# A change to a kernel

A Trainium2 kernel in raw Bass. Each change is traced through the code before it is run; then its result is given, and at the end why.

## The inputs

From the reference program:

~~~python
D_MODEL = 1024
BATCH = 1
SEQ = 256
DEPTH = 1
SB_HEADS = 8
SB_HEAD_DIM = 64
SB_WIDTH = SB_HEADS * SB_HEAD_DIM
SB_BLOCK = 128
GLA_HEADS = 4
GLA_DK = 64
GLA_DV = 128
GLA_KW = GLA_HEADS * GLA_DK
GLA_VW = GLA_HEADS * GLA_DV
GLA_RANK = 16
GLA_TAU = 16.0
GLA_CHUNK = 64
D_FF = 2816
CONV_WIDTH = 3
EPS = 1e-6
IN_SIZES = (SB_WIDTH, SB_WIDTH, SB_WIDTH,
            GLA_KW, GLA_KW, GLA_VW, GLA_VW,
            GLA_RANK,
            D_MODEL, D_MODEL)
IN_TOTAL = sum(IN_SIZES)
D_POOL = D_MODEL // 2
POOL_WINDOWS = (2, 4, 8, 16)
N_POOL_GROUPS = len(POOL_WINDOWS)
POOL_GROUP_DIM = D_POOL // N_POOL_GROUPS
V_HEAD_DIM = 64
N_HEADS = (D_MODEL // 2) // V_HEAD_DIM
D_ATTN = N_HEADS * V_HEAD_DIM
D_MIX = D_POOL + D_ATTN
QK_NOPE_DIM = 64
QK_ROPE_DIM = 32
QK_DIM = QK_NOPE_DIM + QK_ROPE_DIM
Q_LORA_RANK = D_MODEL // 4
KV_LORA_RANK = D_MODEL // 8
ROPE_THETA = 10000.0
Q_BLOCK = 128
D_IN_PROJ = D_POOL + Q_LORA_RANK + KV_LORA_RANK + QK_ROPE_DIM
N_EXPERTS = 32
def setup_inputs(seed=0):
    out = dict(first_inputs(seed))
    for name, value in second_inputs(seed + 1).items():
        if name != "x":
            out[name + "_2"] = value
    return out
def setup_inputs(seed=0):
    import zlib
    import numpy as np
    out = dict(_drawn_inputs(seed))
    spreads = {}
    factors = {'b_gate': 2.955, 'conv_b': 3.005, 'b_gate_up_2': 8.0, 'b_down_2': 8.0, 'b_router_2': 3.091}
    for name, (base, spread) in spreads.items():
        noise = np.random.default_rng([zlib.crc32(name.encode()), seed]).standard_normal(out[name].shape)
        drawn = base * np.exp(spread * noise) if base else spread * noise
        out[name] = __import__('jax').numpy.asarray(drawn.astype(out[name].dtype))
    for name, factor in factors.items():
        out[name] = (out[name] * factor).astype(out[name].dtype)
    return out
~~~

## The kernel

This version passes the check below. Parts that the changes do not touch are left out, as marked.

~~~python
from contextlib import ExitStack
import numpy as np
import concourse.bass as bass
from concourse import mybir
from concourse.alu_op_type import AluOpType as ALU
F32 = mybir.dt.float32
F32R = mybir.dt.float32r
I32 = mybir.dt.int32
U32 = mybir.dt.uint32
ACT = mybir.ActivationFunctionType
X = mybir.AxisListType.X
P = 128
T = 256
NB = T // P
D = 1024
KT = D // P
# ... lines 17 to 27 left out
E, TOPK, FE = 32, 4, 1024
SWIGLU_ALPHA, SWIGLU_LIMIT = 1.702, 7.0
SLOTS = 64
OVER = (T * TOPK) // (SLOTS + 1)
JOBS = E + OVER + 1
RING = 6
CW = 2048
GU, DN = 8, 4
PAIRS = GU // 2
# ... lines 37 to 67 left out
class Results:
    def __init__(self, order, s, banks, first=0):
        self.at = {name: n for n, (name, _) in enumerate(order)}
        self.order, self.s, self.banks, self.first = order, s, banks, first
    def bank(self, name):
        return self.banks[(self.first + self.at[name]) % 8]
    def filled(self, name):
        return self.s.filled, self.at[name] + 1
    def drained(self, name):
        n = self.at[name]
        who = self.order[n][1]
        return drained_sem(self.s, who), sum(w == who for _, w in self.order[: n + 1])
    def room(self, name):
        n = self.at[name]
# ... lines 82 to 93 left out
def spread(ap, n):
    shape = [int(x) for x in ap.shape]
    return ap.unsqueeze(len(shape)).to_broadcast(shape + [n])
# ... lines 97 to 135 left out
        self.nc, self.w, self.s, self.t, self.out, self.banks = nc, w, s, t, out, banks
# ... lines 137 to 141 left out
def build(nc, w, out):
    with ExitStack() as ctx:
        s = Semaphores(lambda name: ctx.enter_context(nc.semaphore(name)))
        banks = [ctx.enter_context(nc.psum_tensor(f"bank{n}", [P, 512], F32)) for n in range(8)]
        def into(stack):
            def new(name, shape, dtype=F32):
                return stack.enter_context(nc.sbuf_tensor(name, [P, *shape], dtype))
# ... lines 149 to 154 left out
        t.h_n = t.x_n
# ... lines 156 to 181 left out
def pair_slot(g, pair):
    n, ring = (2 * pair, g.t.ring) if 2 * pair < RING else (2 * pair - RING, g.t.ring_b)
    return ring[:, n:n + 2, :].rearrange("p c n -> p (c n)")
def nth(m, o, per, add):
    return o * per + add if m is None else m * per + (o * per + add)
def expert_landed(g, e, slot):
    before = g.n_moe // RING if slot < RING else 0
# ... lines 189 to 192 left out
def sync_program(g, sp):
# ... lines 194 to 206 left out
    def load_ffn(i, kind, turns=0, i0=0):
        n = ffn_chunk(g, kind, i0)
        dst = t.ring[:, n % RING, :].rearrange("p (k m) -> p k m", k=2 if kind == "o" else KT)
        if kind == "o":
            src = ffn_out[:, bass.ds(i * 2, 2), :]
        else:
            src = ffn_in[:, :, bass.ds(i * 256 + (D_FF if kind == "g" else 0), 256)]
# ... lines 214 to 240 left out
    gate_up = w["w_gate_up_2"].rearrange("e (c p i) n -> e c p (i n)", p=P, i=2)
    down = w["w_down_2"].rearrange("e (h p i) n -> e h p (i n)", h=2, p=P)
    def load_gu(e, pair):
        sp.dma_start(pair_slot(g, pair), gate_up[e, pair]).then_inc(s.job_landed(2 * pair), 16)
    def load_down(e, h):
        sp.dma_start(pair_slot(g, PAIRS + h), down[e, h]).then_inc(s.job_landed(GU + 2 * h), 16)
# ... lines 247 to 257 left out
    with sp.Fori(0, E - 1) as m:
        last = sp.value_load(t.job_last[0:1, bass.ds(m, 1)], min_val=0, max_val=E + OVER - 1)
        for pair in range(PAIRS):
            if pair < PAIRS - 1:
                sp.wait_ge(s.gu_used, last * (PAIRS - 1) + (pair + 1))
            else:
                sp.wait_ge(s.gu_full, last * 4 + 4)
            load_gu(m + 1, pair)
# ... lines 266 to 276 left out
def gpsimd_program(g, pool):
    s, t = g.s, g.t
    step = Steps(pool, s.pool_step)
    def triangle(ap, op, sign, fill, n=P):
        step(pool.affine_select(out=ap, in_=ap, compare_op=op, fill=fill, base=0, pattern=[[sign, n]],
                                channel_multiplier=-sign))
# ... lines 283 to 311 left out
    pool.tensor_tensor(t.gain2[:], vec(t, "norm_end", 0, KT), vec(t, "attn_norm", 0, KT), ALU.mult).then_inc(s.gains, 1)
    pool.tensor_tensor(t.w_router[:], t.w_router[:], spread(vec(t, "ffn_norm", 0, KT), E), ALU.mult).then_inc(s.gains, 1)
# ... lines 314 to 318 left out
    for q in range(2):
        rows = slice(CH * q, CH * q + CH)
# ... lines 321 to 361 left out
    step(pool.memset(t.back[0:E, :], -float(SLOTS)))
    step(pool.iota(t.iota_i[:, 0:JOBS], pattern=[[1, JOBS]], base=0, channel_multiplier=0))
    step(pool.tensor_copy(t.iota_f[:, 0:JOBS], t.iota_i[:, 0:JOBS]))
    step(pool.iota(t.iota_i[:, 0:2 * SLOTS], pattern=[[0, 2], [1, SLOTS]], base=0, channel_multiplier=0))
    step(pool.tensor_copy(t.iota_s[:], t.iota_i[:, 0:2 * SLOTS]))
    step(pool.memset(t.bias_col[:, 0:SLOTS], 1.0))
    step(pool.memset(t.bias_col[:, SLOTS:], 0.0))
# ... lines 369 to 373 left out
    for n in range(4):
# ... lines 375 to 379 left out
        src, dst = dst, (t.win_b if dst is t.win_a else t.win_a)
# ... lines 381 to 388 left out
def scalar_program(g, act):
    s, t, w, r1, r2 = g.s, g.t, g.w, g.r1, g.r2
    step = Steps(act, s.act_step)
# ... lines 392 to 394 left out
    act.dma_start(t.vec_c[0:PAIRS, :], w["vectors"]["ffn_norm"].rearrange("a (k n) -> (a k) n", k=PAIRS)).then_inc(
# ... lines 396 to 410 left out
    def square(name, sem, value, b=0, scratch=None):
        k = NORM_AT[name]
        act.wait_ge(sem, value)
        scratch = t.x_n[:, 0, :] if scratch is None else scratch
        act.activation(scratch, t.h[:, b, :], ACT.Square, accum_out=t.msq[:, k, b:b + 1]).then_inc(s.act_msq, 1)
    def pair(r, name):
        return r.bank(name)[:].rearrange("p (k n) -> p k n", k=2)
    for n in range(2):
        take(r1, f"sbq{n}", t.sb_q[:, 2 * n:2 * n + 2, :], pair(r1, f"sbq{n}"), scale=SB_D ** -0.5)
    for n in range(2):
        take(r1, f"sbk{n}", t.sb_k[:, 2 * n:2 * n + 2, :], pair(r1, f"sbk{n}"))
    def log_term(dst, src, done):
        step(act.activation(dst, src, ACT.Abs))
        step(act.activation(dst, dst, ACT.Exp, scale=-1.0))
        act.activation(dst, dst, ACT.Ln, bias=1.0).then_inc(done, 1)
    for half in range(2):
        for h in range(4 * half, 4 * half + 4):
            take(r1, f"z{h}", t.z[:, h, :], r1.bank(f"z{h}")[:, 0:384])
        act.wait_ge(*r1.drained(f"z{4 * half + 3}"))
        hs = slice(4 * half, 4 * half + 4)
        log_term(t.sb_l[:, hs, :], t.z[:, hs, :], s.sb_log)
    for n in range(2):
        src = pair(r1, f"gr{n}")
# ... lines 434 to 438 left out
    def weights_of_half(half):
        hs = slice(4 * half, 4 * half + 4)
        act.wait_ge(s.sb_arg, half + 1)
        act.activation(t.sb_l[:, hs, :], t.z[:, hs, :], ACT.Exp).then_inc(s.sb_w, 1)
    def gate(n):
        act.wait_ge(*r1.filled(f"gate{n}"))
        if n >= 4:
            for i in range(2):
                ins = act.activation(t.gates[:, 2 * n + i, :], pair(r1, f"gate{n}")[:, i, :], ACT.Sigmoid,
# ... lines 448 to 452 left out
        for i in range(2):
            ins = act.activation(t.gates[:, 2 * n + i, :], pair(r1, f"gate{n}")[:, i, :], ACT.Exp, scale=-1.0,
# ... lines 455 to 467 left out
    for n in range(2):
        act.wait_ge(*r1.filled(f"att{n}"))
        for q in range(2):
            rows = slice(CH * q, CH * q + CH)
# ... lines 472 to 505 left out
    act.wait_ge(s.y_ready, KT)
# ... lines 507 to 539 left out
    for b in range(NB):
        for n in range(2):
            src = r2.bank(f"kv{b}{n}")[:].rearrange("p (h x) -> p h x", h=4)
            hs = slice(4 * n, 4 * n + 4)
# ... lines 544 to 546 left out
    for n in range(4):
        take(r2, f"kT{n}", t.k_T[0:QK, 2 * n:2 * n + 2, :], pair(r2, f"kT{n}")[0:QK])
    act.wait_ge(s.gains, 4)
    for n in range(2):
        act.wait_ge(*r2.filled(f"pm{n}"))
        for i in range(2):
            f = 2 * n + i
            act.activation(t.y_pool[:, f, :], pair(r2, f"pm{n}")[:, i, :], ACT.Identity, bias=t.pool_b2[:, f:f + 1],
                           scale=t.pool_g2[:, f:f + 1]).then_inc(s.pool_y, 1)
    for n in range(2):
        for i in range(2):
            f = 2 * n + i
            ins = act.activation(t.y_sq[:, f, :], pair(r2, f"pm{n}")[:, i, :], ACT.Square, bias=t.pool_b1[:, f:f + 1],
# ... lines 560 to 563 left out
    def soft(h):
        for b in range(NB):
            cs = slice(0, P) if b == 0 else slice(P, 3 * P)
# ... lines 567 to 586 left out
    for b in range(NB):
        act.activation(t.h_n[:, b, :], t.h[:, b, :], ACT.Copy,
                       scale=t.rstd[:, NORM_AT["moe"], b:b + 1]).then_inc(s.h_ready, 1)
# ... lines 590 to 594 left out
    def crossed_down(m, o):
        act.wait_ge(s.d_used, nth(m, o, DN, DN))
        if m is not None or o > 0:
            act.wait_ge(s.y_summed, nth(m, o, 2, 0))
        act.activation(t.y_cross[0:SLOTS, :], g.banks[4][SLOTS:, :], ACT.Copy).then_inc(s.y_crossed, 1)
        act.activation(t.y_cross[SLOTS:, :], g.banks[5][0:SLOTS, :], ACT.Copy).then_inc(s.y_crossed, 1)
# ... lines 601 to 605 left out
    def mix(m, o):
        act.wait_ge(s.weights_turned, nth(m, o, 1, 1))
        act.wait_ge(s.combined, nth(m, o, 2, 2))
        act.activation(t.spread[:], g.banks[7][:, 0:T], ACT.Copy).then_inc(s.mix_ready, 1)
        act.activation(t.slot_gate[:], g.banks[7][:, T:T + 1], ACT.Copy).then_inc(s.mix_ready, 1)
    def crossed_gate_up(m, o):
        if m is not None or o > 0:
            act.wait_ge(s.summed, nth(m, o, 4, 0))
        for n in range(4):
            there, here = (slice(SLOTS, P), slice(0, SLOTS)) if n % 2 == 0 else (slice(0, SLOTS), slice(SLOTS, P))
            act.wait_ge(s.gu_full, nth(m, o, 4, n + 1))
            act.activation(t.cross[here, n // 2, :], g.banks[n][there, :], ACT.Copy).then_inc(s.crossed, 1)
    def sigmoid(m, o):
        act.wait_ge(s.gate_ready, nth(m, o, 1, 1))
        if m is not None or o > 0:
# ... lines 621 to 641 left out
    more = act.value_load(t.job_count[0:1, 0:1], min_val=E - 2, max_val=E + OVER - 2)
# ... lines 643 to 657 left out
def vector_program(g, dve):
    s, t, w, r1, r2 = g.s, g.t, g.w, g.r1, g.r2
    step = Steps(dve, s.dve_step)
# ... lines 661 to 689 left out
    bank, done = out_of(r1, "vec")
# ... lines 691 to 695 left out
    def turned(prefix, dst, gain, b, h):
        bank, done = out_of(r1, f"{prefix}{b}{h}")
        dve.tensor_tensor(dst[:, 4 * h:4 * h + 4, b * P:(b + 1) * P], bank[:].rearrange("p (k n) -> p k n", k=4),
                          spread(vec(t, gain, 4 * h, 4), P), ALU.mult).then_inc(done, 1)
# ... lines 700 to 702 left out
    bank, done = out_of(r1, "vecb")
    step(dve.tensor_copy(t.gain_x[:].rearrange("p (c i) -> p i c", i=2),
                         bank[:, P:P + KT].rearrange("p (i c) -> p i c", i=2)))
# ... lines 706 to 723 left out
        step(dve.scalar_tensor_tensor(out=sin_arg, in0=t.turns[:], scalar=-part, in1=sin_arg, op0=ALU.mult,
                                      op1=ALU.add))
# ... lines 726 to 734 left out
        bank, done = out_of(r1, f"sbv{b}")
        dve.tensor_copy(t.sb_v[:, b, :], bank[:]).then_inc(done, 1)
    def two(r, name):
        bank, done = out_of(r, name)
        return bank[:].rearrange("p (k n) -> p k n", k=2), done
    bank, done = two(r1, "gq")
    dve.tensor_scalar(t.g_q[:], bank, GLA_DK ** -0.5, None, ALU.mult).then_inc(done, 1)
    bank, done = two(r1, "gk")
    dve.tensor_copy(t.g_k[:], bank).then_inc(done, 1)
    def softplus_of(half):
        hs = slice(4 * half, 4 * half + 4)
        dve.wait_ge(s.sb_log, half + 1)
        step(dve.scalar_tensor_tensor(out=t.sb_s[:, hs, :], in0=t.z[:, hs, :], scalar=0.0, in1=t.sb_l[:, hs, :],
                                      op0=ALU.max, op1=ALU.add))
        for h in range(4 * half, 4 * half + 4):
            dve.tensor_tensor(t.sb_s[:, h, :], t.sb_s[:, h, :], t.sb_keep[:], ALU.mult).then_inc(s.sb_soft, 1)
    def arguments_of(half):
        for h in range(4 * half, 4 * half + 4):
            bank, done = out_of(r1, f"c{h}")
            dve.tensor_tensor(t.z[:, h, :], t.z[:, h, :], bank[:, 0:384], ALU.subtract).then_inc(done, 1)
        dve.wait_ge(*r1.drained(f"c{4 * half + 3}"))
        for h in range(4 * half, 4 * half + 4):
# ... lines 757 to 763 left out
        bank, done = out_of(r1, f"gv{b}")
        dve.tensor_copy(t.g_v[:, b, :], bank[:]).then_inc(done, 1)
    bank, done = out_of(r1, "ga")
    dve.tensor_copy(t.ga_T[0:RANK, :], bank[0:RANK, 0:T]).then_inc(done, 1)
    softplus_of(1)
    bank, done = two(r1, "al")
# ... lines 770 to 778 left out
    for k in range(2):
        by_chunk = t.cum[:, k, :].rearrange("p (c n) -> p c n", n=CH)
        ends = t.cum[:, k, CH - 1:T:CH]
        ins = dve.tensor_tensor(t.cum_end[:, k, :].rearrange("p (c n) -> p c n", n=CH), by_chunk, spread(ends, CH),
# ... lines 783 to 799 left out
        step(dve.scalar_tensor_tensor(out=t.gr[:, f, :], in0=t.gr[:, f, :], scalar=vec(t, "gla_g", f),
                                      in1=t.gr_e[:, f, :], op0=ALU.mult, op1=ALU.mult))
    def sb_out(n):
        bank, done = two(r1, f"o{n}")
# ... lines 804 to 806 left out
    sigmoids(t.gates[:, 0:KT])
    for c in range(3):
        if c < 2:
            bank, done = out_of(r1, f"ds{c}")
        else:
            bank = r1.bank("ds0")
        for h in range(GLA_H):
            rows, k = slice(GLA_DK * (h % 2), GLA_DK * (h % 2) + GLA_DK), h // 2
# ... lines 815 to 822 left out
            if (c, h) in ((1, 3), (2, 3)):
                ins.then_inc(s.drained_dve, 1)
                dve.wait_ge(s.drained_dve, r1.drained(f"ds{c - 1}")[1])
# ... lines 826 to 836 left out
    dve.tensor_tensor(on_heads, o_heads, spread(t.rstd[:, NORM_AT["gla"], 0:8], GLA_DV),
                      ALU.mult).then_inc(s.o_n_ready, 1)
    for n in range(2):
        bank, done = two(r1, f"ogt{n}")
        pair = slice(2 * n, 2 * n + 2)
        dve.tensor_tensor(t.o_glaT[:, pair, :], bank, t.gr[:, pair, :], ALU.mult).then_inc(done, 1)
    for f in range(KT):
        bank, done = two(r1, f"y{f}")
# ... lines 845 to 848 left out
        dve.tensor_tensor(y_b, bank[:, 1, :], t.gates[:, KT + f, :], ALU.mult).then_inc(done, 1)
# ... lines 850 to 853 left out
    def add_mixed(n, b):
        bank, done = out_of(r1, f"wo{n}{b}")
        cols = slice(512 * n, 512 * n + 512)
# ... lines 857 to 889 left out
    def ffn(i, q, i0):
# ... lines 891 to 893 left out
        for k in range(2):
            src, dst = t.a_pad[:, q, k, :], t.ff_c[:, q, k, :]
            tap = [t.vec_T[:, bass.ds(i * 2 + (VEC_A["conv_w"] + x * (D_FF // P) + k), 1)] for x in range(3)]
            bias = t.vec_T[:, bass.ds(i * 2 + (conv_b + k), 1)]
# ... lines 898 to 920 left out
    def add_rows(b, n):
        cols = slice(512 * n, 512 * n + 512)
        dve.tensor_tensor(t.h[:, b, cols], t.h[:, b, cols], g.banks[2 * b + n][:], ALU.add).then_inc(s.rows_added, 1)
    def turned_rows(b, h):
        bank, done = out_of(r2, f"nT{b}{h}")
        dve.tensor_tensor(t.h_nT2[:, 4 * h:4 * h + 4, b * P:(b + 1) * P], bank[:].rearrange("p (k n) -> p k n", k=4),
                          spread(t.gain2[:, 4 * h:4 * h + 4], P), ALU.mult).then_inc(done, 1)
# ... lines 928 to 951 left out
    bank, done = out_of(r2, "rb")
# ... lines 953 to 956 left out
    def rope(dst, src, heads, b):
        def table(n):
            ap = t.sin_cos[:, n, b, :]
            return ap if heads is None else ap.unsqueeze(1).to_broadcast([P, heads, HALF])
        sin, cos = table(0), table(1)
        x1, x2 = (src[..., 0:HALF], src[..., HALF:]) if heads is None else (src[:, :, 0:HALF], src[:, :, HALF:])
        d1, d2 = (dst[..., 0:HALF], dst[..., HALF:]) if heads is None else (dst[:, :, 0:HALF], dst[:, :, HALF:])
        tmp = [t.rope_tmp[:, i, 0:1, :].squeeze(1) if heads is None else t.rope_tmp[:, i] for i in range(4)]
# ... lines 965 to 980 left out
        bank, done = two(r2, f"u{n}")
        dve.tensor_tensor(t.u_pad[:, 2 * n:2 * n + 2, 16:], bank,
                          t.token_scale[:].unsqueeze(1).to_broadcast([P, 2, T]), ALU.mult).then_inc(done, 1)
    bank, done = two(r2, "qlT")
    dve.tensor_tensor(t.ql_T[:], bank, spread(vec(t, "g_q_a", 0, 2), T), ALU.mult).then_inc(done, 1)
    bank, done = out_of(r2, "kvT")
# ... lines 987 to 999 left out
        bank, done = two(r2, f"qT{n}")
        dve.tensor_copy(t.q_T[0:QK, 2 * n:2 * n + 2, :], bank[0:QK]).then_inc(done, 1)
    dve.wait_ge(s.consts2, 1)
    for h in range(MH):
        bank, done = out_of(r2, f"s{h}")
        dve.scalar_tensor_tensor(out=t.score[:, h, :], in0=bank[:, 0:384], scalar=QK ** -0.5, in1=t.at_mask[:],
                                 op0=ALU.mult, op1=ALU.add).then_inc(done, 1)
        if h % 4 == 3:
            dve.wait_ge(*r2.drained(f"s{h}"))
            hs = slice(h - 3, h + 1)
# ... lines 1010 to 1012 left out
    bank, done = out_of(r2, "pss")
# ... lines 1014 to 1019 left out
    def add_out(name, norm, n, b):
        cols = slice(512 * n, 512 * n + 512)
        bank, done = out_of(r2, f"{name}{n}{b}")
# ... lines 1023 to 1029 left out
    for b in range(NB):
        bank, done = out_of(r2, f"av{b}")
        dve.tensor_tensor(t.y_att[:, b, :].rearrange("p (h n) -> p h n", h=MH),
                          bank[:].rearrange("p (h n) -> p h n", h=MH), spread(t.row_l[:, :, b], VD),
                          ALU.mult).then_inc(done, 1)
    for b in range(NB):
        bank, done = out_of(r2, f"yt{b}")
        dve.tensor_tensor(t.ya_T[:, :, b * P:(b + 1) * P], bank[:].rearrange("p (k n) -> p k n", k=4),
                          spread(vec(t, "g_out_attn", 0, 4), P), ALU.mult).then_inc(done, 1)
# ... lines 1039 to 1042 left out
    for n in range(2):
        for b in range(NB):
            add_out("pa", "mla", n, b)
            if n == 0:
                dve.wait_ge(s.bias_hi, 1)
                rows = slice(64 * b + 32, 64 * b + 64)
# ... lines 1049 to 1052 left out
    step(dve.tensor_scalar(t.span[:, 0:1], t.part32[:], 0.0, None, ALU.is_equal))
# ... lines 1054 to 1056 left out
        bank, done = out_of(r2, f"lg{b}")
# ... lines 1058 to 1064 left out
    dve.tensor_tensor(t.top_e[:], t.top[:, :, 0:TOPK], spread(t.top[:, :, 0], TOPK),
                      ALU.subtract).then_inc(s.top_ready, 1)
    step(dve.tensor_copy(t.top_f[:], t.top_i[:, :, 0:TOPK]))
    hot_shape = [P, NB, TOPK, E]
    step(dve.tensor_tensor(t.one_hot[:], iota_e.unsqueeze(1).unsqueeze(1).to_broadcast(hot_shape),
                           spread(t.top_f[:], E), ALU.is_equal))
    dve.tensor_reduce(t.mask[:], t.one_hot[:].rearrange("p b k e -> p b e k"), X, ALU.add).then_inc(s.mask_ready, 1)
    dve.wait_ge(s.mask_ready, 1)
    bank, done = out_of(r2, "rk")
    rank = bank[:, 0:NB * E].rearrange("p (b e) -> p b e", b=NB)
    dve.scalar_tensor_tensor(out=t.pos_e[:], in0=rank, scalar=1000.0, in1=t.mask[:], op0=ALU.add,
                             op1=ALU.mult).then_inc(done, 1)
# ... lines 1077 to 1090 stand in the diff
    step(dve.tensor_tensor(t.top_e[:], t.top_e[:], spread(t.top_s[:], TOPK), ALU.mult))
    step(dve.tensor_tensor(t.one_hot[:], t.one_hot[:], spread(t.top_e[:], E), ALU.mult))
    dve.tensor_reduce(t.gate_e[:], t.one_hot[:].rearrange("p b k e -> p b e k"), X, ALU.add).then_inc(s.gates_ready, 1)
    dve.wait_ge(s.gates_ready, 1)
    weights(lambda b: t.pos_e[:, b, 0:1], t.gate_e[:, :, 0])
    dve.wait_ge(s.counted, 1)
    step(dve.tensor_scalar(t.over[0:E, :], g.banks[5][0:E, 0:1], float(SLOTS), None, ALU.is_gt))
    step(dve.scalar_tensor_tensor(out=t.over[0:E, :], in0=g.banks[5][0:E, 0:1], scalar=float(2 * SLOTS),
                                  in1=t.over[0:E, :], op0=ALU.is_gt, op1=ALU.add))
# ... lines 1100 to 1109 stand in the diff
    step(dve.scalar_tensor_tensor(out=t.job_sel[:], in0=t.iota_f[:], scalar=t.span[:, 1:2], in1=t.sel_tmp[:],
                                  op0=ALU.is_le, op1=ALU.mult))
    dve.scalar_tensor_tensor(out=t.block[0:E, :], in0=t.iota_f[0:E, :], scalar=t.span[0:E, 0:1], in1=t.job_sel[0:E, :],
# ... lines 1113 to 1118 stand in the diff
    step(dve.tensor_copy(t.job_last[0:1, :], tables[0:1, 320:320 + E]))
    dve.tensor_scalar(t.job_count[0:1, :], tables[0:1, 320 + E - 1:320 + E], -1.0, None,
                      ALU.add).then_inc(s.jobs_ready, 1)
    dve.wait_ge(s.jobs_ready, 1)
    def sum_y(m, o):
        for c in range(2):
            rows = slice(SLOTS * c, SLOTS * c + SLOTS)
            dve.wait_ge(s.y_crossed, nth(m, o, 2, c + 1))
            dve.tensor_tensor(t.y_sum[rows, :], g.banks[4 + c][rows, :], t.y_cross[rows, :],
                              ALU.add).then_inc(s.y_summed, 1)
    def y_low(m, o):
        dve.wait_ge(s.y_summed, nth(m, o, 2, 2))
        dve.wait_ge(s.y_hi_ready, nth(m, o, 1, 1))
        dve.scalar_tensor_tensor(out=t.y_lo[:], in0=t.y_sum[:], scalar=t.slot_gate[:, 0:1], in1=t.y_hi[:].bitcast(F32),
                                 op0=ALU.mult, op1=ALU.subtract).then_inc(s.y_ready_moe, 1)
    def job_weights(m, o):
        dve.wait_ge(s.weights_turned, nth(m, o, 1, 0))
# ... lines 1136 to 1144 stand in the diff
        dve.wait_ge(s.added, nth(m, o, 4, 4))
        for b in range(NB):
            dve.wait_ge(s.combined, nth(m, o, 2, b + 3))
            for c in range(2):
                cols = slice(512 * c, 512 * c + 512)
                dve.tensor_tensor(t.h[:, b, cols], t.h[:, b, cols], g.banks[4 + c][:], ALU.add).then_inc(s.added, 1)
    def swiglu(m, o):
        own = Steps(dve, s.job_dve_step, nth(m, o, JOB_DVE_STEPS, 0))
        def add_halves(n, dst):
            rows = slice(SLOTS * (n % 2), SLOTS * (n % 2) + SLOTS)
# ... lines 1155 to 1162 left out
        for n in range(2, 4):
            add_halves(n, up)
        dve.wait_ge(s.summed, nth(m, o, 4, 4))
        own(dve.tensor_scalar(up[:], up[:], SWIGLU_LIMIT, -SWIGLU_LIMIT, ALU.min, ALU.max))
        dve.wait_ge(s.sig_ready, nth(m, o, 1, 1))
        own(dve.tensor_tensor(gate[:], gate[:], t.sig[:], ALU.mult))
        if m is not None or o > 0:
            dve.wait_ge(s.act_turned, nth(m, o, 1, 0))
        dve.scalar_tensor_tensor(out=t.act[:], in0=up[:], scalar=1.0, in1=gate[:], op0=ALU.add,
                                 op1=ALU.mult).then_inc(s.act_ready, 1)
# ... lines 1173 to 1178 stand in the diff
        b, cols = q // 2, slice(512 * (q % 2), 512 * (q % 2) + 512)
        dve.wait_ge(s.base_made, q + 1)
        if q > 1:
            dve.wait_ge(s.added, nth(m, 0, 4, 8))
        dve.tensor_tensor(t.h[:, b, cols], t.h[:, b, cols], g.banks[6][:], ALU.add).then_inc(s.base_added, 1)
    def turn(m, final=False):
        sum_y(m, 0)
        y_low(m, 0)
        job_weights(m, 1)
        if not final:
# ... lines 1189 to 1199 left out
        if not final:
            take_x(m, 2)
    more = dve.value_load(t.job_count[0:1, 0:1], min_val=E - 2, max_val=E + OVER - 2)
# ... lines 1203 to 1208 left out
    for b in range(NB):
        dve.wait_ge(s.combined, nth(more, 1, 2, b + 3))
        for c in range(2):
            cols = slice(512 * c, 512 * c + 512)
# ... lines 1213 to 1221 left out
def tensor_program(g, pe):
    s, t, r1, r2, banks = g.s, g.t, g.r1, g.r2, g.banks
    def open_bank(r, name):
        room = r.room(name)
        if room is not None:
# ... lines 1227 to 1231 left out
    def halves(n, m):
        return [chunk(g, n + k // 4, (4, m))[:, k % 4, :] for k in range(KT)]
    def turn_quarter(r, name, src, b, h):
        bank = open_bank(r, f"{name}{b}{h}")
# ... lines 1236 to 1239 left out
    def project_T(r, names, weights, src, f0=0, ready=None):
        for i, name in enumerate(names):
            bank = open_bank(r, name)
            for j in range(2):
                f = f0 + 2 * i + j
                for k, wk in enumerate(weights):
                    if ready is not None and (i, j) == (0, 0):
# ... lines 1247 to 1250 left out
    def project(r, name, b, weights, src, c0, n, ready=None):
        bank = open_bank(r, name)
        for k, wk in enumerate(weights):
            if ready is not None:
# ... lines 1255 to 1260 left out
    bank = open_bank(r1, "vec")
# ... lines 1262 to 1267 left out
    bank = open_bank(r1, "vecb")
    for i in range(2):
        pe.transpose(bank[:, P + PAIRS * i:P + PAIRS * i + PAIRS], t.vec_c[0:PAIRS, i:2 * P:2],
                     t.ident[0:PAIRS, 0:PAIRS])
# ... lines 1272 to 1284 left out
    def head_scores(h):
        bank = open_bank(r1, f"z{h}")
        rows = slice(SB_D * (h % 2), SB_D * (h % 2) + SB_D)
# ... lines 1288 to 1300 left out
    bank = open_bank(r1, "ga")
    for k in range(KT):
        ins = pe.matmul(bank[0:RANK, 0:T], t.w_ga[:, k, :], t.x_nT[:, k, :], start=(k == 0), stop=(k == KT - 1))
# ... lines 1304 to 1309 left out
        bank = open_bank(r1, f"c{h}")
# ... lines 1311 to 1314 left out
    def sb_outputs(n):
        pe.wait_ge(s.sb_w, n + 1)
        bank = open_bank(r1, f"o{n}")
        for h in range(4 * n, 4 * n + 4):
            rows, c0 = slice(SB_D * (h % 2), SB_D * (h % 2) + SB_D), T * (h // 2 % 2)
# ... lines 1320 to 1330 left out
    bank = open_bank(r1, "kend")
# ... lines 1332 to 1336 left out
    def gla_rows(h):
        return slice(GLA_DK * (h % 2), GLA_DK * (h % 2) + GLA_DK)
    def chunk_rows(c):
        return slice(CH * (c % 2), CH * (c % 2) + CH)
    for n in range(2):
        bank = open_bank(r1, f"att{n}")
        for m, (h, b) in enumerate((h, b) for h in (n, n + 2) for b in range(NB)):
            toks = slice(b * P, (b + 1) * P)
# ... lines 1345 to 1350 left out
    for n, cs in enumerate(((0, 2), (1,))):
        bank = open_bank(r1, f"ds{n}")
# ... lines 1353 to 1364 left out
        bank = open_bank(r1, f"og{b}")
# ... lines 1366 to 1380 left out
        bank = open_bank(r1, f"y{f}") if q == 0 else r1.bank(f"y{f}")
# ... lines 1382 to 1391 left out
        bank = open_bank(r1, f"ogt{n}")
# ... lines 1393 to 1402 left out
    for f in range(5, KT):
# ... lines 1404 to 1420 left out
    bank = open_bank(r1, "rb1")
    for b in range(NB):
        ins = pe.matmul(bank[:, b * P:(b + 1) * P], t.ones[:], t.h_diag[:, b, :], start=True, stop=True)
# ... lines 1424 to 1427 left out
    def ffn_parts(kind, i, i0):
        slot = ffn_chunk(g, kind, i0) % RING
        pe.wait_ge(s.ff_lo_pool if kind == "g" else s.ff_lo_dve, ffn_made(kind, i)[1])
        kt = 2 if kind == "o" else KT
        return (t.ff_hi[:, slot, :].rearrange("p (k m) -> p k m", k=kt),
                t.ff_lo[:, "ago".index(kind), :].rearrange("p (k m) -> p k m", k=kt))
    def ffn_in(kind, i, i0, bank, done):
        w_hi, w_lo = ffn_parts(kind, i, i0)
        for f in range(2):
            for k in range(KT):
# ... lines 1438 to 1440 left out
                for part, (wt, ht) in enumerate(((w_hi, t.h_hi), (w_hi, t.h_lo), (w_lo, t.h_hi))):
                    ins = pe.matmul(bank[:, f * T:(f + 1) * T], wt[:, k, f * P:(f + 1) * P], ht[:, k, :],
                                    start=(k == 0 and part == 0), stop=(k == KT - 1 and part == 2))
# ... lines 1444 to 1480 left out
    bank = open_bank(r2, "rb")
    for b in range(NB):
        ins = pe.matmul(bank[:, b * P:(b + 1) * P], t.ones[:], t.diag[:, b, :], start=True, stop=True)
# ... lines 1484 to 1488 left out
    bank = open_bank(r2, "qlT")
# ... lines 1490 to 1493 left out
    bank = open_bank(r2, "kvT")
    for b in range(NB):
        ins = pe.transpose(bank[:, b * P:(b + 1) * P], t.lat_n[:, b, QL:QL + KVL], t.ident[:])
# ... lines 1497 to 1509 left out
    def bias(m, o):
        if m is not None or o > 0:
# ... lines 1512 to 1514 left out
        for n in range(4):
            n = n // 2 + 2 * (n % 2)
            rows, cols = slice(SLOTS * (n // 2), SLOTS * (n // 2) + SLOTS), slice(512 * (n % 2), 512 * (n % 2) + 512)
# ... lines 1518 to 1540 left out
        bank = open_bank(r2, f"pm{m}")
# ... lines 1542 to 1548 left out
        bank = open_bank(r2, f"s{h}")
# ... lines 1550 to 1552 left out
    bank = open_bank(r2, "pss")
# ... lines 1554 to 1558 left out
    def project_out(name, src, c, b):
        at = n + 7 + 2 * "pa".index(name[1]) + c
        landed(at)
        wt = chunk(g, at, (4, 512))
# ... lines 1563 to 1569 left out
        bank = open_bank(r2, f"pt{h}")
# ... lines 1571 to 1575 left out
        bank = open_bank(r2, f"av{b}")
# ... lines 1577 to 1584 left out
        bank = open_bank(r2, f"yt{b}")
# ... lines 1586 to 1596 left out
    def router(b, h):
        bank = open_bank(r2, f"lg{b}") if h == 0 else r2.bank(f"lg{b}")
        pe.wait_ge(*r2.drained(f"rT{b}{h}"))
        for k in range(4 * h, 4 * h + 4):
            ins = pe.matmul(bank[:, 0:E], t.h_T[:, k, b * P:(b + 1) * P], t.w_router[:, k, :], start=(k == 0),
                            stop=(k == KT - 1))
# ... lines 1603 to 1613 left out
    pe.wait_ge(s.mask_ready, 1)
    bank = open_bank(r2, "rk")
    pe.matmul(bank[:, 0:E], t.before[:], t.mask[:, 0, :], start=True, stop=True)
    pe.matmul(bank[:, E:2 * E], t.ones[:], t.mask[:, 0, :], start=True, stop=False)
    pe.matmul(bank[:, E:2 * E], t.before[:], t.mask[:, 1, :], start=False, stop=True).then_inc(s.filled2, 1)
    for b in range(NB):
        ins = pe.matmul(banks[5][0:E, 0:1], t.mask[:, b, :], t.ones[:, 0:1], start=(b == 0), stop=(b == 1))
    ins.then_inc(s.counted, 1)
    keep_awake(2)
    pe.wait_ge(s.pos_ready, 1)
# ... lines 1624 to 1640 stand in the diff
                c, rows = 2 * pair + i, slice(SLOTS * i, SLOTS * i + SLOTS)
                ins = pe.matmul(banks[n][rows, :], t.x_T[:, c, :], job_slot(g, c)[:, 512 * n:512 * n + 512],
                                start=False, stop=(pair == PAIRS - 1), skip_group_check=True)
            if pair == PAIRS - 1:
                ins.then_inc(s.gu_full, 1)
        if pair < PAIRS - 1:
            ins.then_inc(s.gu_used, 1)
    def turn_act(m, o):
        pe.wait_ge(s.act_ready, nth(m, o, 1, 1))
        pe.wait_ge(s.mix_ready, nth(m, o, 2, 2))
# ... lines 1651 to 1653 left out
    def turn_weights(m, o):
        pe.wait_ge(s.mix_in_ready, nth(m, o, 3, 3))
        if m is not None or o > 0:
# ... lines 1657 to 1663 left out
    def combine(m, o, b):
        pe.wait_ge(s.y_ready_moe, nth(m, o, 1, 1))
        if b == 1:
            pe.wait_ge(s.added, nth(m, o, 4, 6))
        for part in (t.y_hi, t.y_lo):
            for c in range(2):
                rows = slice(SLOTS * c, SLOTS * c + SLOTS)
                ins = pe.matmul(banks[4 + c][:], t.spread[rows, b * P:(b + 1) * P], part[rows, :],
                                start=(part is t.y_hi), stop=(part is t.y_lo), skip_group_check=True)
        ins.then_inc(s.combined, 1)
    def down_bias(m, o, q):
        pe.wait_ge(s.b_down_in, 16)
        if q > 0:
            pe.wait_ge(s.base_added, q)
        b, c = q // 2, q % 2
        pe.matmul(banks[6][:], t.gate_T[0:E, b * P:(b + 1) * P], t.b_down[0:E, 512 * c:512 * c + 512], start=True,
                  stop=True).then_inc(s.base_made, 1)
    def last_combine(m, o):
        pe.wait_ge(s.summed, nth(m, o, 4, 4))
        pe.wait_ge(s.y_ready_moe, nth(m, o, 1, 1))
        for b in range(NB):
            for part in (t.y_hi, t.y_lo):
                for c in range(2):
                    rows = slice(SLOTS * c, SLOTS * c + SLOTS)
                    ins = pe.matmul(banks[2 * b + c][:], t.spread[rows, b * P:(b + 1) * P], part[rows, :],
                                    start=(part is t.y_hi), stop=(part is t.y_lo), skip_group_check=True)
            ins.then_inc(s.combined, 1)
    def down(m, o, e):
        pe.wait_ge(s.added, nth(m, o, 4, 4))
        for c in range(DN):
            if c < 2:
                pe.wait_ge(s.act_T_ready, nth(m, o, 2, c + 1))
            if c % 2 == 0:
                pe.wait_ge(*expert_landed(g, e, GU + c))
            for n in range(2):
                for i in range(2):
                    rows, k = slice(SLOTS * i, SLOTS * i + SLOTS), 2 * (c % 2) + i
                    ins = pe.matmul(banks[4 + n][rows, :], t.act_T[:, k, SLOTS * (c // 2):SLOTS * (c // 2) + SLOTS],
                                    job_slot(g, GU + c)[:, D * i + 512 * n:D * i + 512 * n + 512], start=(c == 0),
                                    stop=(c == DN - 1), skip_group_check=True)
# ... lines 1704 to 1710 stand in the diff
    ins.then_inc(s.starts_made, 1)
    gate_up(None, 0, 0, 0)
    bank = open_bank(r2, "gT")
    pe.wait_ge(s.gates_ready, 1)
    for b in range(NB):
        ins = pe.transpose(bank[0:E, b * P:(b + 1) * P], t.gate_e[:, b, :], t.ident[:])
    ins.then_inc(s.filled2, 1)
    pe.wait_ge(s.sel_ready, 1)
    pe.wait_ge(s.pos_T_ready, 1)
    pe.wait_ge(*r2.drained("gT"))
    for b in range(NB):
        toks, pos, gate = (slice(c0, c0 + n) for c0, n in ((b * P, P), (b * JOBS, JOBS), (128 + b * JOBS, JOBS)))
        pe.matmul(banks[4][:, pos], t.pos_T[0:E, toks], t.job_sel[0:E, :], start=True, stop=False)
        pe.matmul(banks[4][:, pos], t.back[0:E, :], t.block[0:E, :], start=False, stop=True)
        pe.matmul(banks[4][:, gate], t.gate_T[0:E, toks], t.job_sel[0:E, :], start=True, stop=True)
    pe.matmul(banks[4][0:1, 256:256 + JOBS], t.part32[0:E, :], t.job_sel[0:E, :], start=True, stop=True)
# ... lines 1727 to 1733 stand in the diff
    bias(None, 1)
    pe.wait_ge(s.jobs_ready, 1)
    down(None, 0, 0)
    def job_turn(m, final=False):
        e = pe.value_load(t.job_expert[0:1, bass.ds(m + 1, 1)], min_val=0, max_val=E - 1)
        gate_up(m, 1, e, 0)
        if final:
            down_bias(m, 1, 0)
        gate_up(m, 1, e, 1)
        combine(m, 0, 0)
        if final:
            down_bias(m, 1, 1)
        gate_up(m, 1, e, 2)
# ... lines 1747 to 1750 left out
        gate_up(m, 1, e, 3)
        if final:
            down_bias(m, 1, 3)
        else:
            gather(m, 2)
# ... lines 1756 to 1759 left out
    more = pe.value_load(t.job_count[0:1, 0:1], min_val=E - 2, max_val=E + OVER - 2)
# ... lines 1761 to 1764 left out
class Semaphores:
    def __init__(self, new):
# ... lines 1767 to 1791 left out
        self.b_down_in = new("b_down_in")
# ... lines 1793 to 1834 left out
        self.pool_y = new("pool_y")
        self.h_ready = new("h_ready")
        self.top_ready = new("top_ready")
        self.top_exp = new("top_exp")
        self.mask_ready = new("mask_ready")
        self.gates_ready = new("gates_ready")
        self.jobs_ready = new("jobs_ready")
        self.bias_hi = new("bias_hi")
        self.bias_ready = new("bias_ready")
        self.picked = new("picked")
# ... lines 1845 to 1850 stand in the diff
        self.gate_ready = new("gate_ready")
        self.sig_ready = new("sig_ready")
        self.act_ready = new("act_ready")
        self.turn_begun = new("turn_begun")
        self.act_turned = new("act_turned")
        self.act_T_ready = new("act_T_ready")
        self.mix_in_ready = new("mix_in_ready")
        self.weights_turned = new("weights_turned")
        self.mix_ready = new("mix_ready")
        self.combined = new("combined")
# ... lines 1861 to 1880 left out
        self.base_made = new("base_made")
# ... lines 1882 to 1890 left out
class Buffers:
    def persistent(self, new):
# ... lines 1893 to 1896 left out
        self.ones = new("ones", [P])
        self.before = new("before", [P])
        self.neg_half = new("neg_half", [8])
        self.inv_freq = new("inv_freq", [HALF])
        self.vec_T = new("vec_T", [ROWS_A + ROWS_B])
        self.zrow = new("zrow", [P + 512], mybir.dt.bfloat16)
        self.g_rows = new("g_rows", [D])
        self.w_router = new("w_router", [KT, E])
        self.b_router = new("b_router", [E])
        self.sin_cos = new("sin_cos", [2, NB, HALF])
# ... lines 1907 to 1912 stand in the diff
        self.job_sel = new("job_sel", [JOBS])
        self.iota_s = new("iota_s", [2 * SLOTS])
        self.job_last = new("job_last", [E], I32)
        self.bias_col = new("bias_col", [2 * SLOTS])
        self.gate_T = new("gate_T", [T])
        self.gain2 = new("gain2", [KT])
        self.gain_x = new("gain_x", [KT])
        self.pool_b1 = new("pool_b1", [4])
        self.pool_b2 = new("pool_b2", [4])
        self.pool_g2 = new("pool_g2", [4])
    def mixer(self, new):
# ... lines 1924 to 1927 left out
        self.pos_i = new("pos_i", [NB], I32)
        self.pos_f = new("pos_f", [NB])
        self.turns = new("turns", [NB, HALF])
        self.turns_i = new("turns_i", [NB, HALF], I32)
        self.ang = new("ang", [2, NB, HALF])
        self.w_ga = new("w_ga", [KT, RANK])
        self.w_alpha = new("w_alpha", [KW])
        self.neg_b_gate = new("neg_b_gate", [16])
        self.x_nT = new("x_nT", [KT, T])
# ... lines 1937 to 1964 left out
    def ffn(self, new):
        self.h_nT = new("h_nT", [KT, T])
        self.h_hi = new("h_hi", [KT, T], F32R)
        self.h_lo = new("h_lo", [KT, T], F32R)
# ... lines 1969 to 1977 left out
    def attention(self, new):
        self.h_nT2 = new("h_nT2", [KT, T])
# ... lines 1980 to 2008 left out
        self.h_T = self.prob_T[:].rearrange("p h n -> p (h n)")[:, 0:KT * T].rearrange("p (k n) -> p k n", k=KT)
        self.iota_i = new("iota_i", [P], I32)
        self.iota_f = new("iota_f", [JOBS])
# ... lines 2012 to 2021 left out
        self.pos_e = new("pos_e", [NB, E])
# ... lines 2023 to 2025 left out
        self.over = new("over", [1])
        self.span = new("span", [2])
        self.sel_tmp = new("sel_tmp", [JOBS])
        self.block = new("block", [JOBS])
    def experts(self, new):
        self.ring_b = new("ring_b", [GU + DN - RING, CW])
        self.x_T = new("x_T", [KT, SLOTS])
        self.act_T = new("act_T", [4, P])
        self.bias_hl = new("bias_hl", [FE], F32R)
# ... lines 2035 to 2041 stand in the diff
        self.spread = new("spread", [T], F32R)
        self.slot_gate = new("slot_gate", [1])
        self.cross = new("cross", [2, 512])
        self.gate = new("gate", [512])
        self.up = new("up", [512])
        self.sig = new("sig", [512])
        self.act = new("act", [512])
        self.y_cross = new("y_cross", [512])
        self.y_sum = new("y_sum", [512])
# ... lines 2051 to 2083 left out
~~~

## The check

Each version is built for the chip and then run in the instruction-level simulator with its race detector on. The run must end, and the outputs must be finite and agree with the reference within bounds. A version can fail by a data race, a semaphore race, a deadlock, NaN or inf, wrong values, a read of memory that it has not written, or a refusal by the build. The simulator fills memory that was never written with NaN and refuses most reads of bytes that still belong to an earlier tile. The race detector takes semaphore waits and drains, with what follows from them, as order. Queue order serves between TensorE's matmuls and transposes, except in the row-tile case below; on another engine it does not order a compute instruction's write after an earlier compute instruction's read, whatever the distance. It also counts as data races, when nothing orders them, two engines on one PSUM bank and 32-partition quadrant, reads included; two matmuls from different row tiles of one tiling mode into one bank and quadrant; and two Pool instructions in which different Q7 cores both read or both write the same 16 partitions, the cores being counted from each operand's start partition. A wait on an engine's compute instruction covers its earlier compute instructions. Most reads of SBUF or PSUM bytes last written under another tensor's name are refused, padding included.

## Change 1, to the kernel above

~~~diff
--- before.py
+++ after.py
@@ -1077,14 +1077,15 @@
     dve.wait_ge(*r2.drained("rk"))
     dve.tensor_scalar(t.pos_e[:], t.pos_e[:], -1000.0, None, ALU.add).then_inc(s.pos_ready, 1)
     dve.wait_ge(s.pos_ready, 1)
-    def pick(at):
+    def pick(q, at):
         for b in range(NB):
-            dve.tensor_scalar(t.picks[:, b, :], t.iota_s[:, 0:SLOTS], at(b), None, ALU.is_equal).then_inc(s.picked, 1)
+            dve.tensor_scalar(t.picks[:, b, q * SLOTS:(q + 1) * SLOTS], t.iota_s[:, 0:SLOTS], at(b), None,
+                              ALU.is_equal).then_inc(s.picked, 1)
     def weights(pos, gate):
         for b in range(NB):
             dve.tensor_scalar(t.mix_in[:, b, :], t.iota_s[:], pos(b), None, ALU.is_equal).then_inc(s.mix_in_ready, 1)
         dve.tensor_copy(t.gate_col[:], gate).then_inc(s.mix_in_ready, 1)
-    pick(lambda b: t.pos_e[:, b, 0:1])
+    pick(0, lambda b: t.pos_e[:, b, 0:1])
     dve.wait_ge(s.top_exp, 1)
     step(dve.tensor_reduce(t.top_s[:], t.top_e[:], X, ALU.add))
     step(dve.reciprocal(t.top_s[:], t.top_s[:]))
@@ -1100,10 +1101,22 @@
     dve.scalar_tensor_tensor(out=t.over[0:E, :], in0=g.banks[5][0:E, 0:1], scalar=float(3 * SLOTS),
                              in1=t.over[0:E, :], op0=ALU.is_gt, op1=ALU.add).then_inc(s.over_ready, 1)
     def take_x(m, o):
-        dve.wait_ge(s.gathered, nth(m, o, 1, 1))
-        dve.tensor_tensor(t.x_T[:], g.banks[6][:].rearrange("p (k n) -> p k n", k=KT),
-                          spread(t.gain_x[:], SLOTS), ALU.mult).then_inc(s.x_ready, 1)
-    take_x(None, 0)
+        dve.wait_ge(s.gathered, nth(m, o, 1, 2))
+        if m is None:
+            half, other = 0, 1
+        else:
+            half = dve.value_load(t.job_half[0:1, bass.ds(m + 1, 1)], min_val=0, max_val=1)
+            other = dve.value_load(t.job_half[0:1, bass.ds(m + 2, 1)], min_val=0, max_val=1)
+        gain = spread(t.gain_x[:, bass.ds(half * 4, 4)], SLOTS)
+        both = g.banks[6][:].rearrange("p (k n) -> p k n", k=KT // 2)
+        dve.tensor_tensor(t.x_T[:, bass.ds(half * 4, 4), :], both[:, :, 0:SLOTS], gain, ALU.mult).then_inc(s.x_ready, 1)
+        dve.tensor_copy(t.x_T[:, bass.ds(other * 4, 4), :], t.x_part[:]).then_inc(s.x_ready, 1)
+        dve.wait_ge(s.x_ready, nth(m, o, 2, 2))
+        dve.tensor_tensor(t.x_part[:], both[:, :, SLOTS:], gain, ALU.mult).then_inc(s.x_parted, 1)
+        dve.tensor_copy(t.h_half[:], t.h_n[:, :, bass.ds(other * 512, 512)]).then_inc(s.half_ready, 1)
+    dve.wait_ge(s.gathered, 1)
+    dve.tensor_tensor(t.x_T[:], g.banks[6][:].rearrange("p (k n) -> p k n", k=KT), spread(t.gain_x[:], SLOTS),
+                      ALU.mult).then_inc(s.x_ready, 2)
     dve.wait_ge(s.starts_made, 1)
     step(dve.tensor_scalar(t.span[:], g.banks[5][:, 0:2], t.part32[:], None, ALU.add))
     step(dve.tensor_scalar(t.sel_tmp[:], t.iota_f[:], t.span[:, 0:1], None, ALU.is_ge))
@@ -1113,6 +1126,8 @@
                              op0=ALU.subtract, op1=ALU.mult).then_inc(s.sel_ready, 1)
     dve.wait_ge(s.tables_made, 1)
     tables = g.banks[4]
+    step(dve.memset(t.job_half[0:1, :], 0))
+    step(dve.memset(t.job_half[0:1, 1:JOBS:2], 1))
     step(dve.tensor_copy(t.job_pos[:], tables[:, 0:NB * JOBS].rearrange("p (b m) -> p b m", b=NB)))
     step(dve.tensor_copy(t.job_gate[:], tables[:, 128:128 + NB * JOBS].rearrange("p (b m) -> p b m", b=NB)))
     step(dve.tensor_copy(t.job_expert[0:1, :], tables[0:1, 256:256 + JOBS]))
@@ -1136,9 +1151,10 @@
         at = bass.ds(nth(m, o, 1, 0), 1)
         weights(lambda b: t.job_pos[:, b, at], t.job_gate[:, :, at].squeeze(2))
     def next_job(m, o):
-        at = bass.ds(nth(m, o, 1, 0), 1)
-        dve.wait_ge(s.gathered, nth(m, o, 1, 0))
-        pick(lambda b: t.job_pos[:, b, at])
+        at, later = (bass.ds(nth(m, o, 1, n), 1) for n in range(2))
+        dve.wait_ge(s.gathered, 1 if m is None else m + 3)
+        pick(0, lambda b: t.job_pos[:, b, at])
+        pick(1, lambda b: t.job_pos[:, b, later])
         dve.wait_ge(s.biased, nth(m, o, 1, 0))
         dve.tensor_scalar(t.bias_sel[:], t.bias_col[:], t.job_sel[:, at], None, ALU.mult).then_inc(s.bias_picked, 1)
     def add_combined(m, o):
@@ -1173,6 +1189,11 @@
         assert own.n == JOB_DVE_STEPS
     dve.sem_inc(s.added, 4)
     next_job(None, 1)
+    dve.wait_ge(s.h_ready, NB)
+    dve.tensor_copy(t.h_half[:], t.h_n[:, :, 0:512]).then_inc(s.half_ready, 1)
+    dve.wait_ge(s.gathered, 2)
+    dve.tensor_tensor(t.x_part[:], g.banks[6][:, 0:4 * SLOTS].rearrange("p (k n) -> p k n", k=4),
+                      spread(t.gain_x[:, 4:8], SLOTS), ALU.mult).then_inc(s.x_parted, 1)
     swiglu(None, 0)
     take_x(None, 1)
     def add_base(m, q):
@@ -1624,17 +1645,26 @@
     for b in range(NB):
         ins = pe.transpose(banks[4][0:E, b * P:(b + 1) * P], t.pos_e[:, b, :], t.ident[:])
     ins.then_inc(s.pos_turned, 1)
-    def gather(m, o):
-        pe.wait_ge(s.picked, nth(m, o, 2, NB))
-        for f in range(KT):
+    def gather_one(f0, n):
+        for f in range(f0, f0 + n):
             k_rows = slice(2 * P * (f // 2) + f % 2, 2 * P * (f // 2) + 2 * P, 2)
             for b in range(NB):
-                ins = pe.matmul(banks[6][:, f * SLOTS:(f + 1) * SLOTS], t.h_n[:, b, k_rows],
-                                t.picks[:, b, :], start=(b == 0), stop=(b == 1))
+                ins = pe.matmul(banks[6][:, (f - f0) * SLOTS:(f - f0 + 1) * SLOTS], t.h_n[:, b, k_rows],
+                                t.picks[:, b, 0:SLOTS], start=(b == 0), stop=(b == 1))
+        ins.then_inc(s.gathered, 1)
+    def gather(m, o):
+        pe.wait_ge(s.picked, nth(m, o, 4, 2))
+        pe.wait_ge(s.half_ready, nth(m, o, 1, 0))
+        pe.wait_ge(s.x_parted, nth(m, o, 1, 0))
+        for f in range(KT // 2):
+            k_rows = slice(2 * P * (f // 2) + f % 2, 2 * P * (f // 2) + 2 * P, 2)
+            for b in range(NB):
+                ins = pe.matmul(banks[6][:, f * P:(f + 1) * P], t.h_half[:, b, k_rows], t.picks[:, b, :],
+                                start=(b == 0), stop=(b == 1))
         ins.then_inc(s.gathered, 1)
     def gate_up(m, o, e, pair):
         if pair == 0:
-            pe.wait_ge(s.x_ready, nth(m, o, 1, 1))
+            pe.wait_ge(s.x_ready, nth(m, o, 2, 2))
         pe.wait_ge(*expert_landed(g, e, 2 * pair))
         for n in range(4):
             for i in range(2):
@@ -1704,7 +1734,8 @@
             ins.then_inc(s.d_used, 1)
     pe.sem_inc(s.combined, 2)
     pe.wait_ge(s.h_ready, NB)
-    gather(None, 0)
+    pe.wait_ge(s.picked, NB)
+    gather_one(0, KT)
     pe.wait_ge(s.over_ready, 1)
     for n, sums in enumerate((t.before4, t.upto4)):
         ins = pe.matmul(banks[5][:, n:n + 1], sums[0:E, :], t.over[0:E, :], start=True, stop=True)
@@ -1727,7 +1758,10 @@
     pe.matmul(banks[4][0:1, 320:320 + E], t.span[0:E, 1:2], t.ident[0:E, 0:E], start=True,
               stop=True).then_inc(s.tables_made, 1)
     turn_weights(None, 0)
-    for pair in range(1, PAIRS):
+    gate_up(None, 0, 0, 1)
+    pe.wait_ge(s.picked, 3 * NB)
+    gather_one(KT // 2, KT // 2)
+    for pair in range(2, PAIRS):
         gate_up(None, 0, 0, pair)
     gather(None, 1)
     turn_act(None, 0)
@@ -1845,6 +1879,8 @@
         self.bias_picked = new("bias_picked")
         self.gathered = new("gathered")
         self.x_ready = new("x_ready")
+        self.x_parted = new("x_parted")
+        self.half_ready = new("half_ready")
         self.gu_full = new("gu_full")
         self.crossed = new("crossed")
         self.summed = new("summed")
@@ -1907,6 +1943,7 @@
         self.msq = new("msq", [len(NORMS), 8])
         self.rstd = new("rstd", [len(NORMS), 8])
         self.job_expert = new("job_expert", [JOBS], I32)
+        self.job_half = new("job_half", [JOBS], I32)
         self.job_count = new("job_count", [1], I32)
         self.job_pos = new("job_pos", [NB, JOBS])
         self.job_gate = new("job_gate", [NB, JOBS])
@@ -2035,7 +2072,9 @@
         self.bias_raw = new("bias_raw", [FE])
         self.b_down = new("b_down", [D])
         self.pos_T = new("pos_T", [T])
-        self.picks = new("picks", [NB, SLOTS])
+        self.picks = new("picks", [NB, 2 * SLOTS])
+        self.x_part = new("x_part", [KT // 2, SLOTS])
+        self.h_half = new("h_half", [NB, 512])
         self.bias_sel = new("bias_sel", [2 * SLOTS], F32R)
         self.mix_in = new("mix_in", [NB, 2 * SLOTS])
         self.gate_col = new("gate_col", [NB])
~~~

### Trace

1. The diff, hunk by hunk.
 - `pick(q, at)` writes `t.picks[:, b, q*64:(q+1)*64]`. The first call becomes `pick(0, …)`.
 - `take_x` now waits `gathered` at `nth(m,o,1,2)`, reads PSUM bank 6 twice, and writes `x_T`, `x_part` and `h_half`. It increments `x_ready` twice, `x_parted` once and `half_ready` once. The take for job 0 is inlined with `x_ready` +2.
 - `job_half` gets two memsets, 0 and then 1 at odd columns.
 - `next_job` makes two picks and changes its `gathered` wait.
 - DVE prologue: `h_half`, wait `gathered` 2, `x_part`.
 - PE: `gather_one`, a new `gather` over 4 feature tiles with 128 slots, and `gate_up` waiting on `x_ready` at 2 per job.
 - PE prologue: `gather_one(0, KT)`, and later `gather_one(4, 4)` between pairs 1 and 2.
 - Two semaphores and the buffers `job_half`, `x_part`, `h_half`, with `picks` doubled.

2. Do the feature halves meet? `gather_one(4,4)` gathers job 1 features 4..7, columns 512..1023, and `x_part` scales them with `gain_x[:, 4:8]`. `gather(None,1)` uses `h_half` = columns 0..511 and picks of jobs 1 and 2. `take_x(None,1)` has half 0, other 1: `x_T[:,0:4]` comes from the bank and `x_T[:,4:8]` from `x_part`. It then stores job 2's half 0 and reloads `h_half` with columns 512..1023. For m=0, `job_half[1]`=1 and `job_half[2]`=0: job 2 takes half 1 from the bank and half 0 from `x_part`. The alternation holds for every m.

3. Are the indices in range? OVER = 1024//65 = 15 and JOBS = 48. `job_count` is at most 45, so the last looped m is 44. For `next_job(m,2)`, `later` is m+3 = 47 at most, inside 48, and `job_half` is read at 46 at most. An unused `later` job only feeds an `x_part` that nobody consumes. The call `next_job(m,2)` itself is on lines left out.

4. Counts of `picked`: 2 after the first pick, 6 after `next_job(None,1)`, 10 after m=0. `gather` waits 4·1+2=6, then 10. `gather_one(4,4)` waits 3·NB=6. These agree.

5. Counts of `gathered`: 1, 2, 3, then m+4. `take_x(None,1)` waits 3 and `take_x(m,2)` waits m+4. `next_job(m,2)` waits m+3, the previous turn's gather, so picks are not overwritten while read. `next_job(None,1)` waits 1, which covers the only earlier reader.

6. Counts of `x_ready`: 2, 4, 6+2m. `gate_up(None,0)` waits 2 and `gate_up(m,1)` waits 2m+4, the second increment of that job's take. `x_parted` and `half_ready` run 1, 2, 3+m; `gather(None,1)` waits 1 on each and `gather(0,2)` waits 2. None is missed.

7. Does the prologue deadlock? PE waits `picked` 6 after `gate_up(None,0,0,1)`. DVE reaches both picks of `next_job(None,1)` with `gathered` 1 already met, before its `biased` wait. DVE then waits `gathered` 2, which PE gives without needing `swiglu`. No cycle shows in the printed lines.

8. SBUF hazards. `x_T` is rewritten only after `gathered`, issued on PE behind the `gate_up` matmuls of the previous job, so those readers are covered. The copy out of `x_part` follows the write through `x_parted` → `gather` → `gathered`. The overwrite of `x_part` follows `dve.wait_ge(s.x_ready, nth(m, o, 2, 2))`. `h_half` is overwritten after the gather that read it. `job_half` is written by two `step` memsets before any `value_load`.

9. Operand legality and space. The DVE instructions in `take_x` have one PSUM input each, with a broadcast or SBUF second input, which the Trainium skill's PSUM page allows. Growth is 512 + 1024 + 4096 + 192 = 5824 bytes per partition; the total cannot be formed from the printed buffers. An increment of 2 on a compute instruction is not otherwise printed; the skill's overview says compute semaphores go by 1, and whether 2 is refused is not shown, so nothing rests on it.

10. Who else writes bank 6? Besides the gathers, `down_bias` runs `pe.matmul(banks[6][:], …)` in the final turn. In the steady loop the next bank 6 writer is `gather`, held by `pe.wait_ge(s.x_parted, …)`. What holds `down_bias(m, 1, 0)`? For q=0 it waits only `b_down_in` ≥ 16; the `base_added` wait is under `if q > 0`.

11. Before the change its protection was indirect. `job_turn(more, final=True)` issues `gate_up(m,1,e,0)` first, whose `x_ready` wait meant the single bank 6 read of `take_x` was finished. Now the last `take_x(more-1, 2)` does this:
 - bank 6 columns `0:SLOTS` into `x_T`, `x_ready` = 2·more+3;
 - `x_part` into `x_T`, `x_ready` = 2·more+4;
 - wait, then `dve.tensor_tensor(t.x_part[:], both[:, :, SLOTS:], gain, …)`, another read of bank 6, signalled by `x_parted`.
 With `more` = 30, `x_ready` reaches 64 before that third instruction, and `gate_up(30,1,e,0)` waits exactly 2·30+4 = 64.

12. Could another edge order the third read before `down_bias`? In the final turn PE performs the `value_load`, then pair 0 with waits on `x_ready` and `expert_landed`, then `down_bias`. The expert load comes from the sync queue, which waits `gu_used` and `gu_full`, both PE increments. `take_x(m,2)` closes the DVE turn, so PE waits belonging to the previous turn (`added`, `act_ready`) are met by earlier DVE instructions. `x_parted` is waited on only in `gather`, and the final turn takes the `down_bias` branch instead. The few lines left out around the PE loop sit before the `job_turn` call or after the gate-up pairs; no printed wait supplies the edge.

13. So a TensorE write of all of bank 6, on 128 partitions, and a VectorE read of its 64-slot halves have no order between them. The PSUM page says to guard by bank and quadrant, and the same bytes are involved here. Pair 0's matmuls make a true overlap less likely in time, but they do not create a semaphore order.

14. Remaining places: `add_base(m,0)` comes after DVE's own read and after `base_made`, so it closes. `gather_one(4,4)` writes bank 6 after `gate_up(None,0,0,0)` waited `x_ready` 2, which follows the DVE read of the first gather; no fault there.

15. Weighing: the arithmetic, counts and prologue agree. One fault is present on every schedule: the last stored `x_part` read of bank 6, itself of no use, is unordered with the first `down_bias` of the final turn. Values would probably still come out right, so the race detector is the expected reporter. The forecast is a data race on PSUM bank 6.

Verdict before the run: it fails with a data race (chance of passing: 9 in 100).

### Result

The version failed with a data race.

~~~text
PsumBankConflict: PSUM bank conflict (core 0): PE WRITE(bank6) and the earlier DVE READ(bank6) both use PSUM bank 6, partitions 0-31, and nothing orders them: the earlier instruction is DVE instruction #1256 and engine PE is only synchronized with DVE instructions through #1255.
Prior Instruction I-2130 : DVE TensorTensor wait:S[x_ready]>=R[DVE_tmp_2127] out=[dt.float32@x_part_set:[[256, 128], [1, 256]]] in=[dt.float32@bank6_set+64:[[512, 128], [128, 4], [1, 64]], dt.float32@gain_x_set:R[DVE_tmp_2110][[8, 128], [1, 4], [0, 64]]] op=AluOpType.mult  update:S[x_parted]++1
Current Instruction I-4078 :  PE Matmult wait:S[b_down_in]>=16 out=[dt.float32@bank6_set:[[512, 128], [1, 512]]] in=[dt.float32@b_down_set:[[1024, 32], [1, 512]], dt.float32@gate_T_set:[[256, 32], [1, 128]]] start_tensor_calc=True stop_tensor_calc=True tile_size=(32, 128) tile_position=(0, 0)  update:S[base_made]++1
~~~

## Trying a fix

Steps 10 to 12 found it: I-2130 is the `x_part` read of bank 6, DVE #1256; the `x_ready` wait covers PE only through #1255. `down_bias(m, 1, 0)`, I-4078, needs the last take's `x_parted`: 1 + 1 + `more` = `more` + 2, which is `nth(m, o, 1, 1)`.

~~~diff
--- before.py
+++ after.py
@@ -1706,4 +1706,6 @@
         if q > 0:
             pe.wait_ge(s.base_added, q)
+        else:
+            pe.wait_ge(s.x_parted, nth(m, o, 1, 1))
         b, c = q // 2, q % 2
         pe.matmul(banks[6][:], t.gate_T[0:E, b * P:(b + 1) * P], t.b_down[0:E, 512 * c:512 * c + 512], start=True,
~~~

The new wait counts the increment carried by the last bank 6 read, so the first `down_bias` follows it; later quarters follow on PE. The count is reached by `take_x(more - 1, 2)`, which needs nothing from the final turn, so no deadlock should arise, and no later `x_parted` increment exists to race. Remaining risk is a second fault in left-out lines, such as a later writer of `h_n`, that the first report hid. Chance of passing: 88 in 100.

The patched version passed the check.

The run confirms that the fault is gone in the simulator, and the check found no second one behind it; the patched version was not run on a chip. The patch cures the fault: it gives up only the unordered overlap of `down_bias(m, 1, 0)` with that last read, and keeps the change whole. A wait in `job_turn`, before the call `down_bias(m, 1, 0)`, would serve as well.

## Why change 1 failed

The deciding rule, in the message and on the Trainium skill's PSUM page, is that accesses of two engines to one bank and quadrant need an order between them. Before the change, `take_x` read bank 6 once and that read itself raised `x_ready`, so pair 0's wait covered it. The page gives an overlap as `PSUM_COLLISION` with wrong read data, so a chip could end with that error if the two meet in time.

The trace in hindsight. Steps 10 to 13 decided it: right instruction pair, right missing edge, and the counts 2·30+4 = 64 recount correctly.

Step 12 is false in one place: left-out lines "sit before the `job_turn` call or after the gate-up pairs". Four of them stand between `gate_up(m, 1, e, 2)` and `gate_up(m, 1, e, 3)`; they follow `down_bias(m, 1, 0)`, so the finding stands.

Step 9 is false in giving each DVE instruction in `take_x` one PSUM input: the two `tensor_copy` instructions, from `t.x_part` and `t.h_n`, read only SBUF, so the limit of one PSUM input is still kept.

Step 3 rested partly on left-out calls of `next_job(m,2)`. Step 9's doubts about space and the `x_ready` increment of 2 are settled by the patched version, which keeps both and passed. No second fault was named, and the run showed none.

To carry over. When one read of a PSUM bank is split into several, check that every later access of another engine to the same bank and quadrant, in the final turn's separate branch too, is ordered after the last of those reads: by a wait on that read or on a later compute instruction of its engine, or by what else follows from waits and drains. A wait that only an earlier one of the reads satisfies does not serve.
